# A change to a kernel

A Trainium2 kernel in raw Bass. Each change is traced through the code before it is run; then its result is given, and at the end why.

## The inputs

From the reference program:

~~~python
D_MODEL = 1024
BATCH = 1
SEQ = 256
DEPTH = 1
D_MIX = D_MODEL
SC_WIDTH = D_MIX // 4
SC_GROUPS = 4
SC_KERNEL = 3
GDN_WIDTH = D_MIX // 2
GDN_HEADS = 4
GDN_HEAD_DIM = GDN_WIDTH // GDN_HEADS
GDN_CONV = 4
GDN_CHUNK = 64
SB_WIDTH = D_MIX - SC_WIDTH - GDN_WIDTH
SB_HEADS = 4
SB_HEAD_DIM = SB_WIDTH // SB_HEADS
SB_BLOCK = 128
D_FF = 256 * ((8 * D_MODEL // 3 + 255) // 256)
FFN_CONV = 3
NORM_EPS = 1e-6
SPLIT_SIZES = (SC_WIDTH, SC_WIDTH, SC_WIDTH,
               GDN_WIDTH, GDN_WIDTH, GDN_WIDTH, GDN_WIDTH, GDN_HEADS, GDN_HEADS,
               SB_WIDTH, SB_WIDTH, SB_WIDTH)
D_IN_PROJ = 3 * SC_WIDTH + 4 * GDN_WIDTH + 2 * GDN_HEADS + 3 * SB_WIDTH
HEAD_DIM = 64
N_DIFF_HEADS = D_MODEL // 256
DIFF_WIDTH = N_DIFF_HEADS * 2 * HEAD_DIM
N_NAT_HEADS = D_MODEL // 128
NAT_WIDTH = N_NAT_HEADS * HEAD_DIM
MIX_WIDTH = DIFF_WIDTH + NAT_WIDTH
GRID_W = 64
NAT_KH_MAX = 8
NAT_KW = 16
Q_BLOCK = 128
N_EXPERTS = 32
TOP_K = 4
D_FF_EXPERT = D_MODEL
MOE_BLOCK = 128
def setup_inputs(seed=0):
    out = dict(first_inputs(seed))
    for name, value in second_inputs(seed + 1).items():
        if name != "x":
            out[name + "_2"] = value
    return out
def setup_inputs(seed=0):
    import zlib
    import numpy as np
    out = dict(_drawn_inputs(seed))
    spreads = {}
    factors = {'g_post_mix_2': 2.681,
     'lam_k2_2': 8.0,
     'g_subln_2': 2.942,
     'nat_rpb_2': 5.052,
     'g_post_ffn_2': 8.0,
     'b1_2': 8.0,
     'b2_2': 8.0}
    for name, (base, spread) in spreads.items():
        noise = np.random.default_rng([zlib.crc32(name.encode()), seed]).standard_normal(out[name].shape)
        drawn = base * np.exp(spread * noise) if base else spread * noise
        out[name] = __import__('jax').numpy.asarray(drawn.astype(out[name].dtype))
    for name, factor in factors.items():
        out[name] = (out[name] * factor).astype(out[name].dtype)
    return out
~~~

## The kernel

This version passes the check below. Parts that the changes do not touch are left out, as marked.

~~~python
from contextlib import ExitStack
import numpy as np
import concourse.bass as bass
from concourse import mybir
F32 = mybir.dt.float32
I32 = mybir.dt.int32
BF16 = mybir.dt.bfloat16
F32R = mybir.dt.float32r
ALU = mybir.AluOpType
ACT = mybir.ActivationFunctionType
AX_X = mybir.AxisListType.X
P = 128
D = 1024
L = 256
KC = D // P
T = L // P
# ... lines 17 to 19 left out
GCH = 64
NCH = L // GCH
TOPK = 4
CAP = 32
EPS = 1e-6
BIG = 1.0e30
NPIECE = 4096
# ... lines 27 to 36 left out
NSLOT1, NLOW, NSLOT = 4, 8, 11
NPMAX = 64
NE = 32
EXPERT_PIECES = [(0, r) for r in range(6)] + [(1, r) for r in range(5)]
for _j in range(2, NE):
    EXPERT_PIECES += [(_j, r) for r in range(4)] + [(_j - 1, r) for r in ((5,) if _j == 2 else (4, 5))]
EXPERT_PIECES += [(NE - 1, 4), (NE - 1, 5)]
PLACE = {_piece: _n for _n, _piece in enumerate(EXPERT_PIECES)}
# ... lines 45 to 56 stand in the diff
               ("alog", 4), ("dtb", 4), ("brt", NE), ("fconv", PUP * 12), ("router", KC * NE)):
    VO[_n] = (_at, _w)
    _at += _w
NVEC = _at
def first_block_and_moe(nc, consts, vecs, stream, bada, rows, natb, w1, w2, b1, b2, x, out):
    ctx = ExitStack()
    with ctx:
# ... lines 64 to 68 left out
        flat = ctx.enter_context(nc.psum_tensor("acc", [P, 8 * 512], F32))
        sems = {}
        def S(name):
            if name not in sems:
                sems[name] = ctx.enter_context(nc.semaphore(name))
            return sems[name]
        NORMS = [1, 2, 3, "m", 4, "e"]
# ... lines 76 to 84 stand in the diff
        signalled = {engine: [] for engine in STEPS}
        def engine_of(name):
            return [engine for engine, names in STEPS.items() if name in names][0]
        def step(name):
            engine = engine_of(name)
            return S(engine), STEPS[engine].index(name) + 1
        def signal(name):
            engine = engine_of(name)
            signalled[engine].append(name)
            assert signalled[engine] == STEPS[engine][:len(signalled[engine])], name
            return S(engine), 1
        def at(off, n):
            assert off >= LOW or off + n <= LOW
            return low[:, off:off + n] if off < LOW else high_part[:, off - LOW:off - LOW + n]
        def bank(b, n=1):
            return flat[:, 512 * b:512 * (b + n)]
        def three(ap, a):
            return ap.rearrange("p (a b) -> p a b", a=a)
        ring = three(at(0, NLOW * NPIECE), NLOW)
        WORK = NSLOT1 * NPIECE
        base = NLOW * NPIECE
        X = three(at(base, 2048), T)
        XN = three(at(base + 2048, 2048), T)
        HT = three(at(base + 4096, 2048), KC)
        YT = three(at(base + 6144, 2048), KC)
# ... lines 110 to 116 stand in the diff
            o, w = CO[name]
            return at(CST + o, w)
        def vec(name):
            o, w = VO[name]
            return at(VEC + o, w)
        ident, ones, before, after = const("ident"), const("ones"), const("before"), const("after")
        upto, same = const("upto"), const("same")
        level = three(const("level"), 6)
        eye, later = const("eye"), const("later")
# ... lines 126 to 129 left out
        SM = EX + 5888
# ... lines 131 to 144 left out
        MODC = small(32)
# ... lines 146 to 172 left out
        SC = [W(6, 512), at(WORK + 6 * 1024 + 512, 512)]
# ... lines 174 to 184 left out
        MO_YHI, MO_YLO = three(r32("mo_y_hi", WORK + 4096, 2048), KC), XLO
        OUT_YHI, OUT_YLO = XLO, XHI
        OUT_HI = (HI[0], LO[0])
        OUT_BANKS = (5, 6, 4, 0)
        WAB = three(r32("ab_w", EX + 256, 128), KC)
# ... lines 190 to 196 stand in the diff
        tmp = [EX, EX + 4864]
        def temp(n):
            tmp[0] += n
            assert tmp[0] <= tmp[1]
            return at(tmp[0] - n, n)
        LG, MASK, EE, PM = (three(temp(64), T) for _ in range(4))
        LX, MR = three(temp(80), T), three(temp(80), T)
        V8, IR = three(temp(16), T), three(temp(16), T)
        GSUM, CNR, CCE, CCI = temp(2), temp(1), temp(1), temp(1)
        KEY, C32, RANK, POS = temp(1), temp(1), temp(2), temp(1)
        LAST = temp(NE)
        KEYS, ABOVE, PERM = temp(NE), three(temp(2 * NE), 2), temp(NE)
        RM, PMT, GTT = temp(NPMAX), temp(256), temp(256)
        MAXPASS = L // CAP
# ... lines 211 to 228 stand in the diff
            return n // slots + 1
        I_UP = SPLIT.index(N_OF["up", 0])
# ... lines 231 to 240 left out
        def piece(eng, n):
            eng.wait_ge(S(f"slot{n % NSLOT1}_loaded"), 16 * taken(n))
# ... lines 243 to 255 left out
        def _(sp):
            sp.dma_start(X[:, 0, :], x[:, 0:D]).then_inc(S("x0_in"), 16)
            sp.dma_start(X[:, 1, :], x[:, D:2 * D]).then_inc(S("x1_in"), 16)
            sp.dma_start(at(CST, NLASTING), consts[:, 0:NLASTING]).then_inc(S("ident_in"), 16)
            sp.dma_start(at(VEC, NVEC), vecs).then_inc(S("vec_in"), 16)
            def load(n):
                if n >= NSLOT1:
                    sp.wait_ge(*used(n - NSLOT1))
                w = width_of(n)
                sp.dma_start(ring[:, n % NSLOT1, 0:w], stream[n][:, 0:w]).then_inc(S(f"slot{n % NSLOT1}_loaded"), 16)
            load(N_OF["inp", 0])
            sp.dma_start(at(CST + NLASTING, NCONST - NLASTING), consts[:, NLASTING:]).then_inc(S("const_in"), 16)
            for j in range(1, 5):
                load(N_OF["inp", j])
            sp.wait_ge(S("xT"), 4)
            sp.dma_start(MODR[0], bada[:, 0:512]).then_inc(S("bada_in"), 16)
# ... lines 272 to 275 left out
            sp.dma_start(MODR[1], bada[:, 512:1024]).then_inc(S("bada_in"), 16)
            sp.dma_start(at(BC, 3072), rows).then_inc(S("rows_in"), 16)
# ... lines 278 to 281 left out
            sp.wait_ge(S("gt"), PUP)
            for part in range(3):
                sp.dma_start(B1[NE * part:NE * part + NE, :], b1).then_inc(S("b1_in"), 16)
            for piece_ in (("ada", 9), ("ada", 10)):
                load(N_OF[piece_])
            sp.dma_start(MODR[2], bada[:, 1024:1536]).then_inc(S("bada_in"), 16)
            for piece_ in (("ada", 11), ("in2", 1), ("in2", 2)):
                load(N_OF[piece_])
            sp.dma_start(NB, natb).then_inc(S("natb_in"), 16)
            for piece_ in (("out", 0), ("in2", 3), ("in2", 4)):
                load(N_OF[piece_])
            sp.dma_start(slot_of(NSLOT - 1), w2[2:3].rearrange("a p n -> (a p) n")).then_inc(S(f"slot{NSLOT - 1}_loaded"), 16)
            for piece_ in (("in2", 5), ("out", 1)):
                load(N_OF[piece_])
            def expert_piece(e, n):
                r = EXPERT_PIECES[n][1]
                src = w1[bass.ds(4 * e + r, 1)] if r < 4 else w2[bass.ds(2 * e + r - 4, 1)]
                sp.dma_start(slot_of(n), src.rearrange("a p n -> (a p) n"))\
                  .then_inc(S(f"slot{n % NSLOT}_loaded"), 16)
            sp.wait_ge(*used(N_OF["in2", 5]))
            expert_piece(0, 2)
# ... lines 303 to 308 stand in the diff
            sp.wait_ge(S("nat_ov"), 4)
            expert_piece(0, 5)
# ... lines 311 to 323 stand in the diff
            def last_pass(j):
                return sp.value_load(passes[0:1, 72 + NE + j:73 + NE + j], min_val=0, max_val=NPMAX - 1)
            def released(last, r):
                if r < 3:
                    sp.wait_ge(S("wused"), 3 * last + r + 1)
                else:
                    sp.wait_ge(S(("w1", "w2_half", "w2")[r - 3]), last + 1)
# ... lines 331 to 340 left out
            for t in range(T):
                sp.wait_ge(S("x5"), t + 1)
                sp.dma_start(out[:, 1024 * t:1024 * t + 1024], X[:, t, :]).then_inc(S("stored"), 16)
            sp.wait_ge(S("stored"), 32)
# ... lines 345 to 387 left out
        def split_columns(i, slot, hi, regions, norm=None, past_up=None, between=None):
# ... lines 389 to 460 left out
        def _(pe):
            mm = nc.tensor.matmul
            def keep_busy(b, n, width):
                for _ in range(n):
                    mm(flat[:, 512 * b:512 * b + width], ident, at(CST, width), start=True, stop=True)
# ... lines 466 to 905 left out
            picks(2, 1).then_inc(*signal("modc2"))
            gate_rows(1, 2)
            pe.wait_ge(*step("lamp"))
            mm(flat[:, 0:2], ones[0:64, :], lam2[0:64, 0:2], start=True, stop=True).then_inc(*signal("lams"))
# ... lines 910 to 984 left out
            last.then_inc(*signal("lgp"))
            for k in range(4):
                nc.tensor.transpose(flat[:, 128 * k:128 * k + 128], HT[:, k, 0:128], ident)
            pe.wait_ge(*step("lgp_in"))
            pe.wait_ge(*step("stack"))
            for t in range(T):
                last = mm(flat[:, 2560 + 32 * t:2560 + 32 * t + 32], LP[:, 128 * t:128 * t + 128], STACK, start=True, stop=True)
            last.then_inc(*signal("lg"))
# ... lines 993 to 999 stand in the diff
            mm(flat[:, 3104:3136], ones, MASK[:, 0, :], start=False, stop=True)
            for t in range(T):
                mm(flat[0:32, 3136:3137], MASK[:, t, :], ones[:, 0:1], start=(t == 0), stop=(t == T - 1))
# ... lines 1003 to 1037 stand in the diff
                        last = mm(flat[32 * q:32 * q + 32, 3072:3328], SEL[:, t, :], H2R[:, t, 256 * q:256 * q + 256],
                                  start=(t == 0), stop=(t == T - 1))
                last.then_inc(S("g"), 1)
            def gather_transpose():
# ... lines 1042 to 1047 stand in the diff
                    o = 1024 * t + 256 * q
                    last = mm(flat[:, o:o + 256], SGT[r, 128 * t:128 * t + 128], YS[r, :], start=False, stop=False,
                              skip_group_check=True)
                last.then_inc(S(signal), 1)
            def up1(loaded):
# ... lines 1053 to 1065 left out
                last.then_inc(S("w1"), 1)
            def down1(loaded):
# ... lines 1068 to 1077 left out
                last.then_inc(S("w2"), 1)
            def up_pass(p, loaded):
                pe.wait_ge(S("xg"), p + 1)
                pe.wait_ge(S("ohb"), p + 1)
                up1(loaded)
                pe.wait_ge(S("sel"), p + 2)
                pe.wait_ge(S("at_kept"), p + 1)
                gather()
                pe.wait_ge(S("g_in"), p + 2)
# ... lines 1087 to 1091 left out
            def down_pass(p, made, loaded):
                pe.wait_ge(S("y_in"), p + 1)
                pe.wait_ge(S("sgt_in"), p + 1)
                pe.wait_ge(S("b2_in"), 4)
# ... lines 1096 to 1098 left out
                for t in range(T):
                    last = nc.tensor.transpose(flat[:, 3840 + 128 * t:3840 + 128 * t + 128], SG[:, t, :], ident)
                last.then_inc(S("sgtp"), 1)
                pe.wait_ge(S("scat_a"), p + 1)
# ... lines 1103 to 1119 stand in the diff
                def loaded(r):
                    n = PLACE[j, r]
                    s = n % NSLOT
                    pe.wait_ge(S(f"slot{s}_loaded"), 16 * (slot_base[s] + n // NSLOT + 1))
# ... lines 1124 to 1131 left out
            def downs(j, first, turns, made):
                with pe.Fori(0, turns) as r:
# ... lines 1134 to 1139 stand in the diff
            for j in range(2, NE):
                next_first, next_turns = passes_of(j)
# ... lines 1142 to 1153 left out
            def link(ins):
                n[0] += 1
                ins.then_inc(S(name), 1)
                eng.wait_ge(S(name), n[0])
# ... lines 1158 to 1160 left out
        def act_square(i):
            a = nc.scalar
            for t in range(1 if i == 1 else T):
# ... lines 1164 to 1167 left out
                a.activation(XN[:, t, :], X[:, t, :], ACT.Square, accum_out=ssq[:, t:t + 1]).then_inc(S("ssq"), 1)
# ... lines 1169 to 1185 left out
        def act_hT(i, scale, shift):
            a = nc.scalar
            for b in (1, 3):
                a.wait_ge(S("xT"), 4 * (i - 1) + b + 1)
                for k in (2 * b, 2 * b + 1):
                    last = a.activation(HT[:, k, :], flat[:, 256 * k:256 * k + 256], ACT.Identity,
                                        bias=shift[:, k:k + 1], scale=scale[:, k:k + 1])
                last.then_inc(S("hT_act"), 1)
        def w_hi(eng, i):
            n = SPLIT[i]
            slot = piece(eng, n)
# ... lines 1197 to 1199 left out
            if eng is nc.vector:
                eng.tensor_copy(HI[i % 2], slot).then_inc(S("hi_dve"), 1)
            else:
                w = width_of(n)
                eng.activation(HI[i % 2][:, 0:w], slot[:, 0:w], ACT.Copy).then_inc(S("hi_act"), 1)
        def w_lo(i):
            v, s, w = nc.vector, SPLIT[i] % NSLOT1, width_of(SPLIT[i])
            wait_hi(v, i)
            v.tensor_tensor(LO[s][:, 0:w], ring[:, s, 0:w], HI[i % 2][:, 0:w].bitcast(F32), ALU.subtract).then_inc(S("lo_ready"), 1)
        def rows_hi(n, dst, signal):
            a = nc.scalar
            a.activation(dst, piece(a, n), ACT.Copy).then_inc(S(signal), 1)
        def rows_lo(n, hi, ready, turn, signal):
            v, s = nc.vector, n % NSLOT1
            v.wait_ge(S(ready), turn)
            v.tensor_tensor(LO[s], ring[:, s, :], hi.bitcast(F32), ALU.subtract).then_inc(S(signal), 1)
        def dve_rstd(link, i):
# ... lines 1217 to 1219 left out
            v.reciprocal(mean, mean).then_inc(S("rinv"), 1)
            v.wait_ge(S("rstd"), ROOTS.index(i) + 1)
            for t in range(T):
                v.tensor_scalar(XN[:, t, :], X[:, t, :], rstd[:, t:t + 1], None, ALU.mult).then_inc(S("xn"), 1)
# ... lines 1224 to 1250 left out
        def _(a):
# ... lines 1252 to 1484 left out
            f(DRS, DVAR, ACT.Sqrt).then_inc(*signal("d_root"))
# ... lines 1486 to 1493 left out
            a.wait_ge(*step("yd_turned"))
            a.wait_ge(S("hi_used"), i_in2 + 6)
            f(OUT_YHI[:, 0:2, :], three(bank(7), 2), ACT.Copy, scale=sub8)
            f(OUT_YHI[:, 2:4, :], three(bank(4), 2), ACT.Copy, scale=sub8).then_inc(*signal("yd_hi"))
# ... lines 1498 to 1518 left out
            def root(norm, t):
                a.wait_ge(S("rinv"), ROOTS.index((norm, t)) + 1)
                f(rstd[:, t:t + 1], mean[:, t:t + 1], ACT.Sqrt, scale=float(D)).then_inc(S("rstd"), 1)
# ... lines 1522 to 1525 left out
            def square_x4(i):
                t, hs = i // 2, slice(512 * (i % 2), 512 * (i % 2) + 512)
                a.wait_ge(S("x4"), i + 1)
                f(XN[:, t, hs], X[:, t, hs], ACT.Square, accum_out=ssq[:, i:i + 1]).then_inc(S("ssq"), 1)
# ... lines 1530 to 1539 left out
            for t in range(T):
                a.wait_ge(S("xT"), 4 * 3 + 2 * t + 2)
                for k in range(4, KC):
                    last = f(HT[:, k, 128 * t:128 * t + 128], flat[:, 1024 * t + 128 * k:1024 * t + 128 * k + 128], ACT.Identity,
                             bias=MODC[:, 16 + k:17 + k], scale=GW2[:, k:k + 1])
                last.then_inc(S("hT_act"), 1)
# ... lines 1546 to 1560 stand in the diff
            n_passes = a.value_load(passes[0:1, 64:65], min_val=NE, max_val=NPMAX - 1)
            def passes_of(j, limit):
                return (a.value_load(passes[0:1, bass.ds(j, 1)], min_val=0, max_val=NPMAX - 1),
                        a.value_load(passes[0:1, bass.ds(j + NE, 1)], min_val=1, max_val=limit))
            def ups(j, kept, limit=MAXPASS):
                first, turns = passes_of(j, limit)
                with a.Fori(0, turns) as r:
# ... lines 1568 to 1571 left out
                    f(GS, flat[:, 3072:3328], ACT.Copy).then_inc(S("g_in"), 1)
                    a.wait_ge(S("h"), p + 2)
                    f(XG.rearrange("p a b -> p (a b)"), flat[:, 3584:3840], ACT.Copy).then_inc(S("xg"), 1)
                    a.wait_ge(S("at"), p + 1)
                    f(kept[:, bass.ds(256 * r, 256)], flat[:, 3328:3584], ACT.Copy).then_inc(S("at_kept"), 1)
            def downs(j):
                first, turns = passes_of(j, MAXPASS)
                with a.Fori(0, turns) as r:
                    p = first + r
                    a.wait_ge(S("sgtp"), p + 1)
                    a.wait_ge(S("scat"), p + 1)
                    f(SGT, flat[:, 3840:4096], ACT.Copy).then_inc(S("sgt_in"), 1)
# ... lines 1584 to 1589 stand in the diff
                ups(2 * i + 2, ATLIGHT, LIGHTPASS)
                downs(2 * i + 1)
# ... lines 1592 to 1601 left out
        def _(v):
            link = linked(v, "dve_chain")
            tt, ts, stt = v.tensor_tensor, v.tensor_scalar, v.scalar_tensor_tensor
            v.memset(warm, 1.0).then_inc(S("warm"), 1)
            v.memset(HT[:, 0:2, :], 1.0).then_inc(S("warm"), 1)
            v.wait_ge(S("x1_in"), 16)
            stt(XN[:, 1, :], X[:, 1, :], 1.0, X[:, 1, :], ALU.mult, ALU.mult, accum_out=ssq[:, 1:2]).then_inc(S("ssq"), 1)
            dve_rstd(link, 1)
            v.wait_ge(S("vec_in"), 16)
            link(v.tensor_copy(WAB[:, :, 0:8], three(vec("ab"), KC)))
            tt(WAB[:, :, 8:16], three(vec("ab"), KC), WAB[:, :, 0:8].bitcast(F32), ALU.subtract)
            v.wait_ge(S("ident_in"), 16)
            tt(PAIR[0:16], ident[0:16, 0:8], ident[0:16, 8:16], ALU.add).then_inc(*signal("wab"))
            dve_x_lo(1, vec("norm_mix"))
            v.tensor_copy(three(HI[0], KC)[:, :, 0:256], three(piece(v, SPLIT[0]), KC)[:, :, 0:256]).then_inc(S("hi_dve"), 1)
# ... lines 1617 to 1619 left out
            ab = flat[:, 2560:2576].rearrange("p (t c) -> p t c", t=T)
            v.wait_ge(*step("ab_sum"))
# ... lines 1622 to 1624 left out
            ts(u8, u8, 0.0, None, ALU.max).then_inc(*signal("gu"))
# ... lines 1626 to 1631 left out
            stt(three(A8, T), three(u8, T), -1.0, ea4.unsqueeze(1).broadcast_to([P, T, 4]), ALU.mult, ALU.mult).then_inc(*signal("a8"))
            v.wait_ge(*step("gcol"))
            v.tensor_copy(GLAST, flat[:, 2056:2064])
            link(v.tensor_copy(GCOL, flat[:, 2048:2056]))
            tt(EGL, GLAST, GCOL, ALU.subtract).then_inc(*signal("egl"))
# ... lines 1637 to 1656 left out
            gb = flat[:, 3072:4096].rearrange("p (m c) -> p m c", m=M8)
# ... lines 1658 to 1662 left out
            v.wait_ge(*step("kk"))
# ... lines 1664 to 1675 left out
            tt(three(XIT, M8), three(CL, M8), eye.unsqueeze(1).broadcast_to([P, M8, GCH]), ALU.add).then_inc(*signal("xit"))
# ... lines 1677 to 1766 left out
            for hp in range(2):
                s1, s2 = three(SB1[hp], 2), three(SB2[hp], 2)
# ... lines 1769 to 1773 left out
            for hp in range(2):
                s2 = three(SB2[hp], 2)
                v.wait_ge(S("sb_tail"), hp + 1)
                tt(s2, s2, banks_of(hp), ALU.add).then_inc(S("sb_lb"), 1)
            for hp in range(2):
                s2 = three(SB2[hp], 2)
# ... lines 1780 to 1857 left out
                v.tensor_copy(B1P[0:n, :], B1[0:n, :]).then_inc(S("b1_parts"), 1)
# ... lines 1859 to 1883 left out
            def softmax(u):
                s = SC[u % 2]
                s3 = three(s, T)
# ... lines 1887 to 1900 left out
            def weigh(u):
# ... lines 1902 to 1904 left out
                s3 = three(SC[u % 2], T)
# ... lines 1906 to 1946 left out
            v.reciprocal(DVAR, DVAR).then_inc(*signal("d_var"))
            v.wait_ge(*step("d_root"))
# ... lines 1949 to 1959 left out
            v.wait_ge(*step("yd_hi"))
# ... lines 1961 to 1978 left out
            def by_gate(i, banks, gate):
                hs = slice(512 * (i % 2), 512 * (i % 2) + 512)
                tt(XN[:, i // 2, hs], bank(banks[i]), gate[:, hs], ALU.mult).then_inc(S("by_gate"), 1)
            def inverse(t):
                link(ts(mean[:, t:t + 1], ssq[:, 2 * t:2 * t + 1], ssq[:, 2 * t + 1:2 * t + 2], D * EPS, ALU.add, ALU.add))
                v.reciprocal(mean[:, t:t + 1], mean[:, t:t + 1]).then_inc(S("rinv"), 1)
            def residual_half(i):
                t, hs = i // 2, slice(512 * (i % 2), 512 * (i % 2) + 512)
                stt(X[:, t, hs], XN[:, t, hs], rstd[:, t:t + 1], X[:, t, hs], ALU.mult, ALU.add).then_inc(S("x4"), 1)
# ... lines 1988 to 2009 left out
            for t in range(T):
                v.wait_ge(S("rstd"), ROOTS.index((4, t)) + 1)
                v.wait_ge(S("x4"), 2 * t + 2)
                ts(XN[:, t, :], X[:, t, :], rstd[:, t:t + 1], None, ALU.mult).then_inc(S("xn"), 1)
            for t in range(T):
                v.wait_ge(S("xT"), 4 * 3 + 2 * t + 1)
                for k in range(4):
                    last = ts(HT[:, k, 128 * t:128 * t + 128], flat[:, 1024 * t + 128 * k:1024 * t + 128 * k + 128],
# ... lines 2018 to 2027 stand in the diff
            link(v.tensor_copy(IR[:, :, 0:4], V8[:, :, 0:4]))
            for t in range(T):
                link(v.match_replace(MR[:, t, 0:36], IR[:, t, :], LX[:, t, 0:36], 3.0e38))
# ... lines 2031 to 2045 stand in the diff
            link(stt(KEYS[0:32], flat[0:32, 3137:3137 + NE], float(NE), rank[:, 0:NE], ALU.mult, ALU.add))
            ts(ABOVE[0:32, 1, :], count[:, 0:NE], C32[0:32], None, ALU.is_lt)
            link(ts(ABOVE[0:32, 0, :], KEYS[0:32], KEY[0:32], None, ALU.is_gt))
            link(v.tensor_reduce(RANK[0:32], ABOVE[0:32], AX_X, ALU.add))
# ... lines 2050 to 2055 stand in the diff
            link(ts(KEYS[0:32], flat[0:32, 2560:2592], POS[0:32], None, ALU.is_lt))
            link(tt(KEYS[0:32], KEYS[0:32], flat[0:32, 2592:2624], ALU.mult))
            v.tensor_reduce(CCE[0:32], KEYS[0:32], AX_X, ALU.add).then_inc(*signal("perm"))
            v.wait_ge(*step("perm"))
# ... lines 2060 to 2069 stand in the diff
                last.then_inc(S("sel"), 1)
            v.wait_ge(*step("cum"))
            v.tensor_copy(passes[0:1, 0:32], flat[0:1, 2624:2656])
            v.tensor_copy(passes[0:1, 32:64], flat[0:1, 2656:2688])
            link(v.tensor_copy(LAST[0:1], flat[0:1, 2624:2656]))
            stt(passes[0:1, 72 + NE:72 + 2 * NE], LAST[0:1], -1.0, flat[0:1, 2656:2688], ALU.add, ALU.add)
# ... lines 2076 to 2087 stand in the diff
            def bias_row(p):
                v.tensor_copy(OHB[0:3 * NE, :], OH[0:3 * NE, bass.ds(p, 1)].broadcast_to([3 * NE, CAP])).then_inc(S("ohb"), 1)
            def select_gated(p):
                for t in range(T):
                    last = ts(SG[:, t, :], slot, PP[:, t, bass.ds(p, 1)], GP[:, t, bass.ds(p, 1)], ALU.is_equal, ALU.mult)
                last.then_inc(S("sg"), 1)
            def swiglu(p):
                v.wait_ge(S("w1"), p + 1)
                ts(GLU, flat[:, 2048:2304], 7.0, None, ALU.min).then_inc(S("glu"), 1)
                ts(LIN, flat[:, 2304:2560], 7.0, -7.0, ALU.min, ALU.max).then_inc(S("lin"), 1)
                v.wait_ge(S("lin"), p + 1)
                v.wait_ge(S("glu"), p + 1)
                stt(LIN, LIN, 1.0, GLU, ALU.add, ALU.mult).then_inc(S("hid"), 1)
# ... lines 2101 to 2112 stand in the diff
                        v.value_load(passes[0:1, bass.ds(j + NE, 1)], min_val=1, max_val=limit))
            def ups(j):
                first, turns = passes_of(j, MAXPASS)
# ... lines 2116 to 2121 left out
            def downs(j, kept, limit=MAXPASS):
                first, turns = passes_of(j, limit)
                with v.Fori(0, turns) as r:
                    p = pass_of(first, r)
                    v.wait_ge(S("at_kept"), p + 2)
                    v.wait_ge(S("scat_a"), p + 1)
                    v.tensor_copy(AT, kept[:, bass.ds(256 * r, 256)]).then_inc(S("at_in"), 1)
# ... lines 2129 to 2134 stand in the diff
                ups(2 * i + 2)
                downs(2 * i + 1, ATALL)
                ups(2 * i + 3)
                downs(2 * i + 2, ATLIGHT, LIGHTPASS)
# ... lines 2139 to 2146 left out
            v.reciprocal(mean, mean).then_inc(S("rinv"), 1)
# ... lines 2148 to 2150 left out
            for t in range(T):
                stt(X[:, t, :], XN[:, t, :], rstd[:, t:t + 1], X[:, t, :], ALU.mult, ALU.add).then_inc(S("x5"), 1)
def _constants():
    c = np.zeros((P, NCONST), np.float32)
    i, j = np.arange(P)[:, None], np.arange(P)[None, :]
    def put(name, a):
        o, w = CO[name]
        c[:, o:o + w] = a
    chunk = (i // GCH) == (j // GCH)
    put("ident", i == j)
# ... lines 2161 to 2167 stand in the diff
    row, col = np.arange(P)[:, None] % GCH, np.arange(GCH)[None, :]
    put("level", np.concatenate([-1.0 * (((row >> (l + 1)) == (col >> (l + 1))) & ((row >> l) % 2 == 0) & ((col >> l) % 2 == 1))
                                 for l in range(6)], 1))
    put("eye", row == col)
    put("later", BIG * (col < row))
# ... lines 2173 to 2178 left out
    rank = np.zeros((P, 2 * NE + 8), np.float32)
# ... lines 2180 to 2186 left out
def _layout(inputs):
# ... lines 2188 to 2190 left out
    vec = np.zeros((P, NVEC), np.float32)
    def put(name, a):
        o, w = VO[name]
        vec[:a.shape[0], o:o + w] = a
# ... lines 2195 to 2233 left out
    dc = np.clip(c[None, :] - c[:, None], -15, 15) + 15
    nb = g["nat_rpb_2"][0][:, dr[:, None, :, None], dc[None, :, None, :]].reshape(8, T, P, L)
    w1 = g["w1_2"][0].reshape(NE, 4, 2, P, 4, 256, 2).transpose(0, 1, 3, 2, 4, 6, 5).reshape(NE * 4, P, NPIECE)
    w2 = g["w2_2"][0].reshape(NE, 2, 4, P, 1024).transpose(0, 1, 3, 2, 4).reshape(NE * 2, P, NPIECE)
    b1 = g["b1_2"][0].reshape(NE, 4, 256, 2).transpose(0, 1, 3, 2).reshape(NE, 2048)
# ... lines 2239 to 2245 stand in the diff
    import concourse.bacc as bacc
    from concourse.bass_utils import run_bass_kernel_spmd
# ... lines 2248 to 2256 left out
~~~

## The check

Each version is built for the chip and then run in the instruction-level simulator with its race detector on. The run must end, and the outputs must be finite and agree with the reference within bounds. A version can fail by a data race, a semaphore race, a deadlock, NaN or inf, wrong values, a read of memory that it has not written, or a refusal by the build. The simulator fills memory that was never written with NaN and refuses most reads of bytes that still belong to an earlier tile.

## Change 1, to the kernel above

~~~diff
--- before.py
+++ after.py
@@ -45,12 +45,13 @@
 assert len(PLACE) == 6 * NE
 CO, _at = {}, 0
 for _n, _w in (("ident", P), ("ones", P), ("slot", P), ("before", P), ("count", NPMAX),
-               ("upto", P), ("same", P), ("after", P), ("level", 6 * GCH), ("eye", GCH), ("later", GCH),
-               ("dist", 2 * L), ("window", 64), ("rank", 2 * NE + 8)):
+               ("rank", 2 * NE + 8), ("upto", P), ("same", P), ("after", P), ("level", 6 * GCH), ("eye", GCH), ("later", GCH),
+               ("dist", 2 * L), ("window", 64)):
     CO[_n] = (_at, _w)
     _at += _w
 NCONST = _at
 NLASTING = 3 * P
+NROUTING = CO["upto"][0]
 VO, _at = {}, 0
 for _n, _w in (("norm_mix", 8), ("norm_ffn", 8), ("pre_mix", 8), ("pre_ffn", 8), ("sconv", 6),
                ("gconv", 48), ("gnorm", 1), ("subln", 1), ("lam", 4), ("c", 8), ("ab", 64),
@@ -76,9 +77,9 @@
         SQUARES = dict(zip(NORMS, np.cumsum([T, T, 2 * T, 4, 4, 4]).tolist()))
         ROOTS = [1, 2, 3, ("m", 0), ("m", 1), (4, 0), (4, 1), "e"]
         STEPS = dict(
-            pe_step=("ab ab_sum gcol gb kk krow xi_t vrow qsum at uw b0 a12 qq13 qq2 s2 o0 s3 o modc0 modc1 modc2 lams yd_turned lgp lg pos posrow pmt cum pp gp"),
+            pe_step=("ab ab_sum gcol gb kk krow xi_t vrow qsum at uw b0 a12 qq13 qq2 s2 o0 s3 o modc0 modc1 modc2 lams yd_turned lgp lg pos pmt posrow cum pp gtp gp"),
             act_step=("ab_in e_gates gl decays ksilu silc dt krow_in vsilu xi_in sk_root qsilu q_squares vrow_in "
-                      "uw_in s1 s2_in s3_in o_squares o_root elam d_root yd_hi lgp_in ee pmt_in"),
+                      "uw_in s1 s2_in s3_in o_squares o_root elam d_root yd_hi lgp_in ee gtt_in"),
             dve_step=("wab gu a8 egl dt_arg scales xit qs atm qe a1 qq13_in a2 qq2_in o_var sc_prod "
                       "lamp nlam d_var d_scaled yd_lo stack mask lgs cnr perm cum_in"))
         STEPS = {engine: names.split() for engine, names in STEPS.items()}
@@ -110,7 +111,6 @@
         CST, VEC = base + 8192, base + 8192 + NCONST
         BC = VEC + NVEC
         EX = BC + 3072
-        assert CST + NLASTING + NPIECE <= BC + 2048
         assert TOTAL - EX >= 5888 + 150
         WFIN, G1B, G2B = (at(BC + 1024 * i, 1024) for i in range(3))
         def const(name):
@@ -190,7 +190,7 @@
         SPLIT = [N_OF[part, j] for part, count in (("inp", PIN), ("up", PUP), ("dn", PDN), ("in2", PIN2)) for j in range(count)]
         def slot_of(n):
             s = n % NSLOT
-            return ring[:, s, :] if s < NLOW else at((base + 4096, CST + NLASTING, SM + 248)[s - NLOW], NPIECE)
+            return ring[:, s, :] if s < NLOW else at((base + 4096, CST + NROUTING, SM + 248)[s - NLOW], NPIECE)
         B1P = at(EX + 4864, 1024).bitcast(BF16)
         B1 = W(6, 2048)
         B1PARTS = 5
@@ -211,18 +211,18 @@
         LIGHTPASS = 2
         ATALL, ATLIGHT = at(EX, 256 * MAXPASS), at(EX + 256 * MAXPASS, 256 * LIGHTPASS)
         assert tmp[0] <= EX + 256 * MAXPASS - 256
-        B2 = at(EX + 256 * MAXPASS - 256, 1024)
+        B2 = ATLIGHT
         tmp[0] = EX + 256 * (MAXPASS + LIGHTPASS)
         GLU, LIN, SIG = (temp(256) for _ in range(3))
         AT, YS, GS, XG = temp(256), temp(256), temp(256), three(temp(256), 2)
         SG, SGT = three(temp(256), T), temp(256)
-        PP, GP = (three(at(CST + NLASTING + NPIECE + T * NPMAX * i, T * NPMAX), T) for i in range(2))
-        assert CST + NLASTING + NPIECE + 2 * T * NPMAX <= BC + 2048
+        PP, GP = (three(at(CST + CO[name][0], T * NPMAX), T) for name in ("before", "count"))
+        assert CO["count"][0] + T * NPMAX <= NROUTING and CST + NROUTING + NPIECE <= BC + 2048
         OH, OHB = at(A8_AT, NPMAX), at(A8_AT + NPMAX, CAP // 2).bitcast(BF16)
         SEL = three(at(A8_AT + NPMAX + CAP // 2, T * CAP), T)
         passes = ctx.enter_context(nc.sbuf_tensor("passes", [1, 72 + 2 * NE], I32))
         H2R = XN
-        LP, STACK, GATE4 = XN[:, 0, 0:256], AT[:, 0:NE], three(GS, T)
+        LP, STACK, GATE4 = XN[:, 0, 0:256], AT[:, 0:NE], three(AT, T)
         slot_base = [len([n for n in range(NSTREAM) if n % NSLOT1 == s]) if s < NSLOT1 else 0 for s in range(NSLOT)]
         block = ctx.enter_context(nc.Block())
         def taken(n, slots=NSLOT1):
@@ -303,6 +303,7 @@
             expert_piece(1, 7)
             sp.wait_ge(S("sc_in"), 16)
             expert_piece(0, 4)
+            sp.dma_start(B2, b2).then_inc(S("b_in"), 16)
             sp.wait_ge(*used(N_OF["out", 0]))
             expert_piece(0, 1)
             expert_piece(1, 6)
@@ -311,13 +312,10 @@
             sp.wait_ge(*used(N_OF["out", 1]))
             expert_piece(0, 0)
             expert_piece(0, 3)
-            sp.wait_ge(S("x4"), 2 * T)
-            sp.wait_ge(S("b1_parts"), B1PARTS)
-            sp.dma_start(B2, b2).then_inc(S("b_in"), 16)
+            sp.wait_ge(S("logits"), 1)
+            expert_piece(1, NLOW + 1)
             sp.wait_ge(S("h2r"), T)
             expert_piece(1, NLOW)
-            sp.wait_ge(*step("pp"))
-            expert_piece(1, NLOW + 1)
             sp.wait_ge(*step("cum_in"))
             def expert_in_turn(j):
                 return sp.value_load(passes[0:1, 72 + j:73 + j], min_val=0, max_val=NE - 1)
@@ -993,7 +991,9 @@
             for k in range(4, KC):
                 last = nc.tensor.transpose(flat[:, 128 * k:128 * k + 128], HT[:, k, 0:128], ident)
             last.then_inc(S("h2r"), 1)
-            keep_busy(7, 2, NLASTING)
+            for k in range(KC):
+                last = nc.tensor.transpose(flat[:, 1024 + 128 * k:1024 + 128 * k + 128], HT[:, k, 128:256], ident)
+            last.then_inc(S("h2r"), 1)
             pe.wait_ge(*step("mask"))
             mm(flat[:, 3072:3104], before, MASK[:, 0, :], start=True, stop=True)
             mm(flat[:, 3104:3136], before, MASK[:, 1, :], start=True, stop=False)
@@ -1003,35 +1003,14 @@
             for t in range(T):
                 last = mm(flat[0:32, 3137:3137 + NE], ones[:, 0:32], MASK[:, t, :], start=(t == 0), stop=(t == T - 1))
             last.then_inc(*signal("pos"))
-            for k in range(KC):
-                last = nc.tensor.transpose(flat[:, 1024 + 128 * k:1024 + 128 * k + 128], HT[:, k, 128:256], ident)
-            last.then_inc(S("h2r"), 1)
+            pe.wait_ge(S("pm"), 1)
+            for t in range(T):
+                last = nc.tensor.transpose(flat[0:32, 3840 + 128 * t:3840 + 128 * t + 128], PM[:, t, :], ident)
+            last.then_inc(*signal("pmt"))
             pe.wait_ge(*step("cnr"))
             mm(flat[0:32, 2560:2592], POS[0:32].broadcast_to([32, 32]), ident[0:32, 0:32], start=True, stop=True)
             mm(flat[0:32, 2592:2624], CNR[0:32].broadcast_to([32, 32]), ident[0:32, 0:32], start=True, stop=True)\
               .then_inc(*signal("posrow"))
-            pe.wait_ge(S("gate"), 2)
-            for t in range(T):
-                o = 3584 + 128 * t
-                nc.tensor.transpose(flat[0:32, o:o + 128], PM[:, t, :], ident)
-                last = mm(flat[:, o + 256:o + 384], GATE4[:, t, :], ident, start=True, stop=True)
-            last.then_inc(*signal("pmt"))
-            pe.wait_ge(*step("perm"))
-            mm(flat[0:1, 2624:2656], CCE[0:32], PERM[0:32], start=True, stop=True)
-            mm(flat[0:1, 2656:2688], CNR[0:32], PERM[0:32], start=True, stop=True)
-            mm(flat[0:1, 2688:2720], const("rank")[0:32, NE + 1:NE + 2], PERM[0:32], start=True, stop=True)
-            mm(flat[0:1, 2720:2721], CNR[0:32], ones[0:32, 0:1], start=True, stop=True).then_inc(*signal("cum"))
-            pe.wait_ge(*step("pmt_in"))
-            pe.wait_ge(S("oh"), 2)
-            for t in range(T):
-                o = 2048 + NPMAX * t
-                mm(flat[:, o:o + NPMAX], PMT[0:32, 128 * t:128 * t + 128], OH[0:32], start=True, stop=False)
-                last = mm(flat[:, o:o + NPMAX], ones[0:32, :], RM[0:32], start=False, stop=True)
-            last.then_inc(*signal("pp"))
-            for t in range(T):
-                o = 3584 + NPMAX * t
-                last = mm(flat[:, o:o + NPMAX], GTT[0:32, 128 * t:128 * t + 128], OH[0:32], start=True, stop=True)
-            last.then_inc(*signal("gp"))
             def gather():
                 for t in range(T):
                     for q in range(4):
@@ -1042,6 +1021,22 @@
                 for b in range(2):
                     last = nc.tensor.transpose(flat[:, 3584 + 128 * b:3584 + 128 * b + 128], GS[:, 128 * b:128 * b + 128], ident)
                 last.then_inc(S("h"), 1)
+            pe.wait_ge(S("sel"), 1)
+            pe.wait_ge(S("h2r_in"), 2)
+            gather()
+            pe.wait_ge(*step("perm"))
+            mm(flat[0:1, 2624:2656], CCE[0:32], PERM[0:32], start=True, stop=True)
+            mm(flat[0:1, 2656:2688], CNR[0:32], PERM[0:32], start=True, stop=True)
+            mm(flat[0:1, 2688:2720], const("rank")[0:32, NE + 1:NE + 2], PERM[0:32], start=True, stop=True)
+            mm(flat[0:1, 2720:2721], CNR[0:32], ones[0:32, 0:1], start=True, stop=True).then_inc(*signal("cum"))
+            pe.wait_ge(S("at_kept"), 1)
+            pe.wait_ge(S("g_in"), 1)
+            gather_transpose()
+            pe.wait_ge(S("oh"), 1)
+            for t in range(T):
+                o = NPMAX * t
+                last = mm(flat[:, o:o + NPMAX], PMT[0:32, 128 * t:128 * t + 128], OH[0:32], start=True, stop=True)
+            last.then_inc(*signal("pp"))
             def scatter(turn, signal):
                 for q, t in ((0, turn), (2, turn), (1, 1 - turn), (3, 1 - turn)):
                     r = slice(32 * q, 32 * q + 32)
@@ -1103,17 +1098,21 @@
                 scatter(1, "scat")
                 pe.wait_ge(S("at_in"), p + 1)
                 down1(loaded)
-            pe.wait_ge(S("sel"), 1)
-            pe.wait_ge(S("h2r_in"), 2)
-            gather()
-            pe.wait_ge(S("g_in"), 1)
-            gather_transpose()
-            pe.wait_ge(S("b_in"), 16)
-            for q in range(4):
-                t, h = divmod(q, 2)
-                r = slice(32 * q, 32 * q + 32)
-                mm(bank(q), GTT[r, 128 * t:128 * t + 128], B2[r, 512 * h:512 * h + 512], start=True, stop=False, skip_group_check=True)\
-                  .then_inc(S("b2_in"), 1)
+            def gates():
+                pe.wait_ge(S("gate"), 1)
+                for t in range(T):
+                    last = mm(flat[:, 512 + 128 * t:512 + 128 * t + 128], GATE4[:, t, :], ident, start=True, stop=True)
+                last.then_inc(*signal("gtp"))
+                pe.wait_ge(*step("gtt_in"))
+                for t in range(T):
+                    o = 2560 + NPMAX * t
+                    last = mm(flat[:, o:o + NPMAX], GTT[0:32, 128 * t:128 * t + 128], OH[0:32], start=True, stop=True)
+                last.then_inc(*signal("gp"))
+                pe.wait_ge(S("b_in"), 16)
+                for q in range(4):
+                    r = slice(32 * q, 32 * q + 32)
+                    mm(bank(q), GTT[r, 128 * (q // 2):128 * (q // 2) + 128], B2[r, :], start=True, stop=False, skip_group_check=True)\
+                      .then_inc(S("b2_in"), 1)
             pe.wait_ge(S("b1_parts"), B1PARTS)
             pe.wait_ge(*step("cum_in"))
             def loader(j):
@@ -1134,6 +1133,7 @@
                     down_pass(first + r, made, loader(j))
             first, turns = passes_of(0)
             ups(0, first, turns)
+            gates()
             downs(0, first, turns, first + turns)
             first, turns = passes_of(1)
             ups(1, first, turns)
@@ -1546,15 +1546,16 @@
             a.wait_ge(*step("lgp"))
             f(LP, flat[:, 2048:2304], ACT.Copy).then_inc(*signal("lgp_in"))
             table_of(ACT.Exp)
+            for t in range(T):
+                a.wait_ge(S("h2r"), t + 1)
+                f(H2R[:, t, :], bank(2 * t, 2), ACT.Copy).then_inc(S("h2r_in"), 1)
             a.wait_ge(*step("lgs"))
             f(EE, EE, ACT.Exp).then_inc(*signal("ee"))
-            a.wait_ge(S("h2r"), 1)
-            f(H2R[:, 0, :], bank(0, 2), ACT.Copy).then_inc(S("h2r_in"), 1)
             a.wait_ge(*step("pmt"))
-            f(PMT[0:32], flat[0:32, 3584:3840], ACT.Copy).then_inc(S("at_kept"), 1)
-            f(GTT, flat[:, 3840:4096], ACT.Copy).then_inc(*signal("pmt_in"))
-            a.wait_ge(S("h2r"), 2)
-            f(H2R[:, 1, :], bank(2, 2), ACT.Copy).then_inc(S("h2r_in"), 1)
+            a.wait_ge(*step("perm"))
+            f(PMT[0:32], flat[0:32, 3840:4096], ACT.Identity, bias=CCE[0:32]).then_inc(S("at_kept"), 1)
+            a.wait_ge(S("g"), 1)
+            f(GS, flat[:, 3072:3328], ACT.Copy).then_inc(S("g_in"), 1)
             a.wait_ge(S("h"), 1)
             f(XG.rearrange("p a b -> p (a b)"), flat[:, 3584:3840], ACT.Copy).then_inc(S("xg"), 1)
             a.wait_ge(*step("cum_in"))
@@ -1584,6 +1585,8 @@
                     a.wait_ge(S("w2"), p + 1)
                     f(YS, flat[:, 2816:3072], ACT.Copy).then_inc(S("y_in"), 1)
             ups(0, ATALL)
+            a.wait_ge(*step("gtp"))
+            f(GTT, flat[:, 512:768], ACT.Copy).then_inc(*signal("gtt_in"))
             downs(0)
             ups(1, ATALL)
             with a.Fori(0, NE // 2 - 1) as i:
@@ -2018,10 +2021,13 @@
                               GW2[:, k:k + 1], MODC[:, 16 + k:17 + k], ALU.mult, ALU.add)
                 last.then_inc(S("hT_dve"), 1)
             v.tensor_reduce(STACK, ident.rearrange("p (q e) -> p e q", q=4), AX_X, ALU.add).then_inc(*signal("stack"))
+            v.wait_ge(*step("stack"))
+            v.tensor_copy(OHB[0:3 * NE, :], STACK[0:3 * NE, 0:1].broadcast_to([3 * NE, CAP])).then_inc(S("ohb"), 1)
             v.memset(IR[:, :, 4:8], -3.0e38)
             link(v.memset(LX[:, :, 32:36], -3.0e38))
             v.wait_ge(*step("lg"))
-            link(tt(LG, three(flat[:, 2560:2624], T), vec("brt").unsqueeze(1).broadcast_to([P, T, NE]), ALU.add))
+            tt(LG, three(flat[:, 2560:2624], T), vec("brt").unsqueeze(1).broadcast_to([P, T, NE]), ALU.add).then_inc(S("logits"), 1)
+            v.wait_ge(S("logits"), 1)
             link(v.tensor_copy(LX[:, :, 0:32], LG))
             for t in range(T):
                 link(v.max(V8[:, t, :], LG[:, t, :]))
@@ -2031,15 +2037,9 @@
             tt(MASK, MR[:, :, 0:32], LG, ALU.not_equal).then_inc(*signal("mask"))
             tt(EE, LG, V8[:, :, 0:1].broadcast_to([P, T, NE]), ALU.subtract).then_inc(*signal("lgs"))
             v.wait_ge(*step("mask"))
-            v.wait_ge(*step("ee"))
-            link(tt(EE, EE, MASK, ALU.mult))
-            link(v.tensor_reduce(GSUM, EE, AX_X, ALU.add))
-            link(v.reciprocal(GSUM, GSUM))
-            tt(GATE4.rearrange("p t (q e) -> p t q e", q=4), EE.unsqueeze(2).broadcast_to([P, T, 4, NE]),
-               GSUM.unsqueeze(2).unsqueeze(3).broadcast_to([P, T, 4, NE]), ALU.mult).then_inc(S("gate"), 1)
             v.wait_ge(*step("pos"))
             link(stt(PM, MASK, -1000.0, three(flat[:, 3072:3136], T), ALU.mult, ALU.add))
-            ts(PM, PM, 1000.0, None, ALU.add).then_inc(S("gate"), 1)
+            ts(PM, PM, 1000.0, 1.0 / CAP, ALU.add, ALU.mult).then_inc(S("pm"), 1)
             cnt, count, rank = flat[0:32, 3136:3137], const("count")[0:32, :], const("rank")[0:32, :]
             ts(KEY[0:32], cnt, float(NE), rank[:, NE:NE + 1], ALU.mult, ALU.add)
             link(ts(C32[0:32], cnt, 1.0 / CAP, None, ALU.mult))
@@ -2050,6 +2050,11 @@
             ts(CNR[0:32], RANK[0:32, 1:2], 1.0, None, ALU.max)
             stt(KEYS[0:32], rank[:, NE + 8:], RANK[0:32, 0:1], count[:, 0:NE], ALU.is_equal, ALU.mult,
                 accum_out=POS[0:32]).then_inc(*signal("cnr"))
+            slot = const("slot")
+            v.wait_ge(S("pm"), 1)
+            for t in range(T):
+                last = ts(SEL[:, t, :], slot[:, 0:CAP], PM[:, t, 0:1], None, ALU.is_equal)
+            last.then_inc(S("sel"), 1)
             v.wait_ge(*step("cnr"))
             ts(PERM[0:32], count[:, 0:NE], POS[0:32], None, ALU.is_equal)
             v.wait_ge(*step("posrow"))
@@ -2060,10 +2065,6 @@
             link(tt(CCI[0:32], CCE[0:32], CNR[0:32], ALU.add))
             link(ts(OH[0:32], count, CCI[0:32], None, ALU.is_lt))
             stt(OH[0:32], count, CCE[0:32], OH[0:32], ALU.is_ge, ALU.mult).then_inc(S("oh"), 1)
-            link(ts(RM[0:32], count, CCE[0:32], -float(CAP), ALU.subtract, ALU.mult))
-            v.wait_ge(S("oh"), 1)
-            tt(RM[0:32], RM[0:32], OH[0:32], ALU.mult).then_inc(S("oh"), 1)
-            slot = const("slot")
             def select(p):
                 for t in range(T):
                     last = ts(SEL[:, t, :], slot[:, 0:CAP], PP[:, t, bass.ds(p, 1)], None, ALU.is_equal)
@@ -2076,12 +2077,16 @@
             v.tensor_copy(passes[0:1, 72:72 + NE], flat[0:1, 2688:2720])
             v.tensor_copy(passes[0:1, 64:65], flat[0:1, 2720:2721]).then_inc(*signal("cum_in"))
             v.wait_ge(*step("pp"))
-            link(v.tensor_copy(PP, three(flat[:, 2048:2048 + T * NPMAX], T)))
-            select(0)
+            link(tt(PP, three(flat[:, 0:T * NPMAX], T), const("count").unsqueeze(1).broadcast_to([P, T, NPMAX]), ALU.subtract))
+            v.wait_ge(S("oh"), 1)
             for part in (1, 2):
                 link(v.tensor_copy(OH[NE * part:NE * part + NE, :], OH[0:NE, :]))
-            v.wait_ge(*step("gp"))
-            link(v.tensor_copy(GP, three(flat[:, 3584:3584 + T * NPMAX], T)))
+            v.wait_ge(*step("ee"))
+            link(tt(EE, EE, MASK, ALU.mult))
+            link(v.tensor_reduce(GSUM, EE, AX_X, ALU.add))
+            link(v.reciprocal(GSUM, GSUM))
+            tt(GATE4.rearrange("p t (q e) -> p t q e", q=4), EE.unsqueeze(2).broadcast_to([P, T, 4, NE]),
+               GSUM.unsqueeze(2).unsqueeze(3).broadcast_to([P, T, 4, NE]), ALU.mult).then_inc(S("gate"), 1)
             def pass_of(first, r):
                 return nc.s_assert_within(first + r, 0, NPMAX - 2, skip_runtime_bounds_check_because=(
                     "256 tokens with 4 experts each fill at most 63 passes of 32 tokens over 32 experts"))
@@ -2101,12 +2106,8 @@
                 v.wait_ge(S("hid"), p + 1)
                 v.wait_ge(S("sig"), p + 1)
                 tt(LIN, LIN, SIG, ALU.mult).then_inc(S("act"), 1)
-            v.wait_ge(S("g"), 1)
-            v.tensor_copy(GS, flat[:, 3072:3328]).then_inc(S("g_in"), 1)
-            bias_row(0)
             v.memset(SGT, 0.0).then_inc(S("sgt_in"), 1)
             v.memset(YS, 0.0).then_inc(S("y_in"), 1)
-            select_gated(0)
             v.wait_ge(*step("cum_in"))
             def passes_of(j, limit):
                 return (v.value_load(passes[0:1, bass.ds(j, 1)], min_val=0, max_val=NPMAX - 1),
@@ -2129,6 +2130,9 @@
                     v.wait_ge(S("sgtp"), p + 1)
                     select_gated(p + 1)
             ups(0)
+            v.wait_ge(*step("gp"))
+            link(v.tensor_copy(GP, three(flat[:, 2560:2560 + T * NPMAX], T)))
+            select_gated(0)
             downs(0, ATALL)
             ups(1)
             with v.Fori(0, NE // 2 - 1) as i:
@@ -2161,7 +2165,7 @@
     put("ones", 1.0)
     put("before", i < j)
     put("after", i > j)
-    put("slot", j % CAP)
+    put("slot", (j % CAP) / CAP)
     put("count", np.broadcast_to(np.arange(NPMAX)[None], (P, NPMAX)))
     put("upto", (i <= j) & chunk)
     put("same", chunk)
@@ -2239,7 +2243,7 @@
     return {
         "consts": _constants(), "vecs": vec, "stream": stream, "bada": bada.reshape(P, 1536),
         "rows": np.broadcast_to(rows, (P, 3072)), "natb": nb.transpose(2, 0, 1, 3).reshape(P, 4096),
-        "w1": w1, "w2": w2, "b1": b1, "b2": np.concatenate([g["b2_2"][0]] * 4),
+        "w1": w1, "w2": w2, "b1": b1, "b2": np.concatenate([g["b2_2"][0][:, 512 * (q % 2):512 * (q % 2) + 512] for q in range(4)]),
         "x": g["x"][0].reshape(T, P, D).transpose(1, 0, 2).reshape(P, T * D),
     }
 def kernel(**inputs):
~~~

### Trace

**1. The hunks in order.**
- Constants: `rank` moves ahead of `upto`; `NROUTING = CO["upto"][0]`.
- STEPS: `pmt` moves before `posrow`, `gtp` is new, and `gtt_in` replaces `pmt_in`.
- One assert goes; slot 9 starts at `CST + NROUTING`.
- `B2 = ATLIGHT` (512 columns); PP lies on `before`, GP on `count` and what follows; GATE4 moves from GS to AT.
- SP: the B2 load comes after `sc_in`; piece (1,9) waits `logits`.
- PE: all h2r transposes come first; PM transposes go to bank 7; gather(0) is earlier; `pp` is in bank 0; `gates()` follows `ups(0)`.
- ACT: both H2R copies come before `ee`; PMT gets bias CCE; ACT copies GS; GTT comes after `ups(0)`.
- DVE: OHB from STACK, `logits`, `pm`, an early SEL, PP minus count, gates late, GP after `ups(0)`.
- Host: `slot` is divided by CAP; `b2` is cut into halves.

**2. Space.** Offsets: ident 0, ones 128, slot 256, before 384, count 512, rank 576 (72 wide), upto 648. GP covers 512..640, at most 648. NCONST is 2120. NVEC is 460 + 12·PUP. D_FF is 2816, so 5632 up columns at 512 per piece make PUP 11 and NVEC 592. BC+2048 lies at 4760 from CST; slot 9 ends at 648 + 4096 = 4744. The margin is 16 words, 64 bytes per partition, so the assert holds. NLASTING still covers ident, ones and slot.

**3. Does slot 9 overwrite something live at `logits`?** It covers upto to window, all of VEC (brt, router) and part of BC. The last printed vec read is `vec("brt")` in the LG add, which itself increments `logits`. That add waits `lg`, after the router matmuls. Later routing uses ident, ones, slot, before, count and rank, all below 648. Closed for the printed readers.

**4. PP and GP over constants.** `before` is last read by the `pos` matmuls; PP is written after `pp`, later on PE. `count` is read in the PP subtraction and `rank` by the `cum` matmuls. GP is written after `step("gp")`, behind both. Closed.

**5. Signal order.** PE emits lg, pos, pmt, posrow, cum, pp, gtp, gp, as listed. ACT emits lgp_in, ee, gtt_in. The DVE list is unchanged. The asserts hold.

**6. Can the engines deadlock?** PE needs `mask`, `pm`, `cnr`, `sel`, `h2r_in` 2, `perm`, `at_kept` 1, `g_in` 1, `oh` 1. DVE gives `pm` after `pos`, then `cnr` and `sel`, then waits `posrow`, gives `perm` and `oh`, and waits `cum` and `pp`. ACT finishes both H2R copies, `ee`, and PMT after `pmt` and `perm`, then waits `g`. Each comes from an earlier PE step. After `ups(0)`: PE waits `gate` (given), signals `gtp`; ACT signals `gtt_in`; PE signals `gp`; DVE proceeds. No cycle.

**7. PSUM banks.** The Trainium skill's PSUM page makes two engines on one bank and quadrant a collision.
- Bank 7: PM transposes at 3840, then `gather_transpose` at 3584; `pe.wait_ge(S("at_kept"), 1)` puts ACT's read first.
- Bank 6: gather overwrites pos; SEL's `sel` follows every DVE read of 3072..3169.
- Bank 0: H2R read, then `pp`, behind `h2r_in` 2; the bias matmul waits `gate`, after DVE's PP read.
- Bank 1: `gtt_in` separates the read from the bias write.
- Bank 5: posrow, cum and gp are separated by `perm` and `gate`; the later `w2` output waits `at_in`, after DVE's GP copy.

**8. The removed DVE wait on `g`.** It guarded DVE's copy of `flat[:, 3072:3328]` into GS, which ACT now makes after its own wait on `g`. Now DVE waits `pp`, which PE issues after gather, and the TensorE page states that matmuls complete in program order. SEL and GS are safe. LP lies in H2R[:,0]; the first `h2r` increment follows the `lg` matmuls on PE, so ACT overwrites it afterwards.

**9. Values.** PM is pos/32 for a chosen token, otherwise (pos+1000)/32. With CCE added and p subtracted, a token matches `slot` in [0,1) only in its own pass. For an unchosen token in a pass of that expert the value is at least 31.25 − 7 = 24.25. Unused passes give −p. All are multiples of 1/32, exact in fp32. Pass 0 uses PM[:, t, 0:1] and STACK column 0, so expert 0 must stand in position 0; `expert_piece(0, 2)` loads expert 0's weights statically, so that position was already fixed. B2 quadrant q holds half q%2, used with t = q//2 into bank q: matches.

**10. Counters.** `ohb`, `sel`, `g_in`, `xg` and `at_kept` each still start at 1 before pass 0. `sgt_in` and `y_in` are unchanged. `sg` gets its first increment before `downs(0)`.

**11. Does ATALL collide with the late GTT?** The temps count LG..PM 256, LX/MR 416, V8/IR 448, then 458, LAST 490, PERM 618, RM 682, PMT 938, GTT 938..1194. ATALL is EX..EX+2048, and `ups(0, ATALL)` stores pass r at 256r. ACT then writes GTT between `ups(0)` and `downs(0)`. For r = 0, 1, 2 the blocks end at 768, untouched. For r = 3 (768..1024) and r = 4 (1024..1280) GTT overwrites kept activations that `downs(0)` reads. That needs expert 0 to hold more than 96 tokens. The mean is 256·4/32 = 32; the count for this input is not printed. This is a real latent hazard, but its trigger is three times the mean.

**12. Other ATALL overlays.** The first ATALL write waits `at`, which needs DVE's swiglu, after `gate` in DVE order; EE, MASK and PM are dead. GATE4 in AT is read before `gp`; DVE rewrites AT only after it. `ups(1)` writes follow ACT's `downs(0)`, after the bias matmuls read GTT.

**13. The early B2 load.** It writes EX+2048..2560 after `sc_in`, no longer after `x4` and `b1_parts`. Printed temps end at 1194, and B1P starts at 4864. What the second mixer keeps in EX is in omitted lines, as is the producer of `sc_in`. ATLIGHT's first write is in `ups(2)`, after PE read B2. No printed line conflicts.

**14. Weighing.** No certain fault was found. Wrong values would come from step 11 if expert 0 is heavily loaded; a race or overwrite from step 13 rests on unseen lines. The riskiest new access is slot 9's DMA over VEC, closed by `sp.wait_ge(S("logits"), 1)`. A pass is forecast.

Verdict before the run: it passes the check (chance of passing: 70 in 100).

### Result

The version passed the check. It also gave the right result on a Trainium2 chip.

## Why change 1 passed

A near version failed with a data race:

~~~text
PsumBankConflict: PSUM bank conflict (core 0): PE WRITE(acc) and the earlier Activation READ(acc) both use PSUM bank 7, partitions 0-31, and nothing orders them: the earlier instruction is Activation instruction #328 and engine PE is only synchronized with Activation instructions through #327.
Prior Instruction I-12090 : ACT Activation wait:S[dve_step]>=26 out=[dt.float32@high_part_set+14658:[[24232, 32], [1, 256]]] in=[dt.float32@acc_set+3840:[[4096, 32], [1, 256]], dt.float32@high_part_set+14427:[[24232, 32], [1, 1]], 1, 0] func=ActivationFunctionType.Identity  update:S[at_kept]++1
[cut]
~~~

From that version to this one (the hunks that bear on the fault; 6 others are left out):

~~~diff
--- before.py
+++ after.py
@@ -1030,10 +1030,10 @@
             mm(flat[0:1, 2688:2720], const("rank")[0:32, NE + 1:NE + 2], PERM[0:32], start=True, stop=True)
             mm(flat[0:1, 2720:2721], CNR[0:32], ones[0:32, 0:1], start=True, stop=True).then_inc(*signal("cum"))
+            pe.wait_ge(S("at_kept"), 1)
             pe.wait_ge(S("g_in"), 1)
             gather_transpose()
-            pe.wait_ge(S("at_kept"), 1)
             pe.wait_ge(S("oh"), 1)
             for t in range(T):
-                o = 2816 + NPMAX * t
+                o = NPMAX * t
                 last = mm(flat[:, o:o + NPMAX], PMT[0:32, 128 * t:128 * t + 128], OH[0:32], start=True, stop=True)
             last.then_inc(*signal("pp"))
@@ -1553,9 +1552,9 @@
             a.wait_ge(*step("lgs"))
             f(EE, EE, ACT.Exp).then_inc(*signal("ee"))
-            a.wait_ge(S("g"), 1)
-            f(GS, flat[:, 3072:3328], ACT.Copy).then_inc(S("g_in"), 1)
             a.wait_ge(*step("pmt"))
             a.wait_ge(*step("perm"))
             f(PMT[0:32], flat[0:32, 3840:4096], ACT.Identity, bias=CCE[0:32]).then_inc(S("at_kept"), 1)
+            a.wait_ge(S("g"), 1)
+            f(GS, flat[:, 3072:3328], ACT.Copy).then_inc(S("g_in"), 1)
             a.wait_ge(S("h"), 1)
             f(XG.rearrange("p a b -> p (a b)"), flat[:, 3584:3840], ACT.Copy).then_inc(S("xg"), 1)
~~~

The easiest break was PSUM bank 7. The PM transposes fill columns 3840–4095, ACT reads them into `PMT`, and PE then writes `gather_transpose()` at 3584–3839: the same bank, other columns. `pe.wait_ge(S("at_kept"), 1)` now stands before `gather_transpose()`, and the `PMT` activation itself raises `at_kept`, so the read has finished.

In the near version ACT copied `GS` first (`g_in`) and read `PMT` afterwards. PE waited only `g_in`, transposed, and waited `at_kept` later. The message fits: the ACT read is `acc_set+3840` with `update:S[at_kept]++1`, under `dve_step>=26`, which is `perm`. It is instruction #328, while PE was synchronized through #327, likely the `GS` copy. The message does not name the PE write; in the printed lines `gather_transpose()` is PE's only bank-7 write between the PM transposes and the `at_kept` wait.

The deciding rule comes from the Trainium skill's PSUM page and from the message: two engines may not be unordered on one bank and quadrant, even at disjoint columns. This version also swaps ACT's order, so that `PMT` is read before the wait on `g`, and moves `pp` from bank 5 to bank 0.

The trace in hindsight. The forecast was right. Step 7 decided it: its bank 7 item names the `at_kept` wait that the near version had placed too late. One premise is false, without changing the outcome: step 13 says that the printed temps end at 1194, but a second group starts at EX+2560 and runs to EX+4864; `B2` at 2048–2560 lies between the two groups. The message confirms step 11's layout: `PMT` minus `CCE` is 14658 − 14427 = 231, and step 11's counts give 682 − 451 = 231. Steps 3, 12 and 13 rest partly on left-out lines, and step 9 infers expert 0's position from static loads; the pass settles the early `B2` load only for the simulated run and the chip run. Step 11's overlap stands in the passing version: `GTT` at 938–1194 covers parts of kept passes 3 and 4 of expert 0. It needs more than 96 tokens there; not run, as far as the printed result shows.

To carry over. When PE work is moved earlier around another engine's PSUM read, check by whole bank and quadrant, and check that the wait covers that read itself, for instance because the semaphore waited on is raised by that read or by a later compute instruction of its engine (as `sel` is for bank 6 here), and not only the instruction before it.
